# A change to a kernel

A Trainium2 kernel in Tile. Each change is traced through the code before it is run; then its result is given, and at the end why.

## The reference

~~~python
import jax, jax.numpy as jnp
from jax import lax
import numpy as np
D_MODEL = 1024
BATCH = 1
SEQ = 1024
DEPTH = 1
CHUNK = 128
GM_GROUPS = 8
GM_WIDTH = 512
GM_GROUP_DIM = GM_WIDTH // GM_GROUPS
N_HEADS = 8
N_KV_HEADS = 2
HEAD_DIM = 64
Q_PER_KV = N_HEADS // N_KV_HEADS
Q_WIDTH = N_HEADS * HEAD_DIM
KV_WIDTH = N_KV_HEADS * HEAD_DIM
WINDOW = 128
BLOCK = 128
N_BRANCH = 2
D_FF = ((-(-8 * D_MODEL // 3) + 255) // 256) * 256
IN_WIDTH = 2 * GM_WIDTH + Q_WIDTH + 2 * KV_WIDTH + N_BRANCH * D_MODEL
N_MOD = 6
EPS = 1e-6
NEG_INF = -1e30
kernel_name = "hybrid_gmlp_swa_alibi_adaln_encoder"
def rmsnorm(x, gain):
    xf = x.astype(jnp.float32)
    y = xf * lax.rsqrt(jnp.mean(xf * xf, axis=-1, keepdims=True) + EPS)
    return (y * gain.astype(jnp.float32)).astype(x.dtype)
def alibi_slopes():
    h = jnp.arange(1, N_HEADS + 1, dtype=jnp.float32)
    return jnp.exp2(-8.0 * h / N_HEADS)
def gmlp_branch(u, v, v_gain, w_s, b_s):
    b, s, _ = u.shape
    u = jax.nn.gelu(u)
    v = rmsnorm(jax.nn.gelu(v), v_gain)
    v = v.reshape(b, s // CHUNK, CHUNK, GM_GROUPS, GM_GROUP_DIM)
    mixed = jnp.einsum('gts,bnsgc->bntgc', w_s, v) + b_s.T[None, None, :, :, None]
    return u * mixed.reshape(b, s, GM_WIDTH)
def window_attention_branch(q, k, v, q_gain, k_gain, sink):
    b, s, _ = q.shape
    nb = s // BLOCK
    q = rmsnorm(q.reshape(b, s, N_HEADS, HEAD_DIM), q_gain)
    k = rmsnorm(k.reshape(b, s, N_KV_HEADS, HEAD_DIM), k_gain)
    v = v.reshape(b, s, N_KV_HEADS, HEAD_DIM)
    qb = q.reshape(b, nb, BLOCK, N_KV_HEADS, Q_PER_KV, HEAD_DIM)
    def band(t):
        tp = jnp.pad(t, ((0, 0), (BLOCK, BLOCK), (0, 0), (0, 0)))
        tp = tp.reshape(b, nb + 2, BLOCK, N_KV_HEADS, HEAD_DIM)
        return jnp.concatenate([tp[:, :-2], tp[:, 1:-1], tp[:, 2:]], axis=2)
    kb, vb = band(k), band(v)
    logits = jnp.einsum('bnqkgd,bnskd->bnkgqs', qb, kb).astype(jnp.float32) * (HEAD_DIM ** -0.5)
    qi = jnp.arange(BLOCK)[:, None]
    kj = jnp.arange(3 * BLOCK)[None, :]
    dist = jnp.abs(kj - BLOCK - qi)
    kpos = jnp.arange(nb)[:, None] * BLOCK - BLOCK + jnp.arange(3 * BLOCK)[None, :]
    valid = (dist <= WINDOW)[None] & ((kpos >= 0) & (kpos < s))[:, None, :]
    slopes = alibi_slopes().reshape(N_KV_HEADS, Q_PER_KV)
    bias = -slopes[:, :, None, None] * dist.astype(jnp.float32)[None, None]
    logits = jnp.where(valid[None, :, None, None], logits + bias[None, None], NEG_INF)
    sink_logit = jnp.broadcast_to(
        sink.astype(jnp.float32).reshape(1, 1, N_KV_HEADS, Q_PER_KV, 1, 1),
        logits.shape[:-1] + (1,))
    probs = jax.nn.softmax(jnp.concatenate([logits, sink_logit], axis=-1), axis=-1)[..., :-1]
    out = jnp.einsum('bnkgqs,bnskd->bnqkgd', probs.astype(vb.dtype), vb)
    return out.reshape(b, s, Q_WIDTH)
def hybrid_layer(x, c, w_ada, b_ada, norm1_g, w_in, gm_v_g, gm_w_s, gm_b_s,
                 q_norm_g, k_norm_g, attn_sink, w_a, w_b, w_o, norm2_g,
                 w_ffn_in, w_ffn_out):
    mod = jax.nn.silu(c) @ w_ada + b_ada
    sh1, sc1, gt1, sh2, sc2, gt2 = jnp.split(mod[:, None, :], N_MOD, axis=-1)
    h = rmsnorm(x, norm1_g) * (1.0 + sc1) + sh1
    z = h @ w_in
    cuts = np.cumsum([GM_WIDTH, GM_WIDTH, Q_WIDTH, KV_WIDTH, KV_WIDTH, D_MODEL]).tolist()
    u, v, q, k, va, gate_a, gate_b = jnp.split(z, cuts, axis=-1)
    a_out = gmlp_branch(u, v, gm_v_g, gm_w_s, gm_b_s) @ w_a
    b_out = window_attention_branch(q, k, va, q_norm_g, k_norm_g, attn_sink) @ w_b
    merged = jax.nn.sigmoid(gate_a) * a_out + jax.nn.sigmoid(gate_b) * b_out
    x = x + gt1 * (merged @ w_o)
    h2 = rmsnorm(x, norm2_g) * (1.0 + sc2) + sh2
    f_gate, f_up = jnp.split(h2 @ w_ffn_in, 2, axis=-1)
    x = x + gt2 * ((jax.nn.silu(f_gate) * f_up) @ w_ffn_out)
    return x
def setup_inputs(seed: int = 0) -> dict:
    key = jax.random.key(seed)
    ks = jax.random.split(key, 20)
    f32 = jnp.float32
    def nrm(k, shape, scale):
        return jax.random.normal(k, shape, f32) * scale
    def gain(k, shape):
        return 1.0 + 0.02 * jax.random.normal(k, shape, f32)
    L, D = DEPTH, D_MODEL
    return {
        "x": nrm(ks[0], (BATCH, SEQ, D), 1.0),
        "c": nrm(ks[1], (BATCH, D), 1.0),
        "w_ada": nrm(ks[2], (L, D, N_MOD * D), 0.5 * D ** -0.5),
        "b_ada": nrm(ks[3], (L, N_MOD * D), 0.02),
        "norm1_g": gain(ks[4], (L, D)),
        "w_in": nrm(ks[5], (L, D, IN_WIDTH), D ** -0.5),
        "gm_v_g": gain(ks[6], (L, GM_WIDTH)),
        "gm_w_s": nrm(ks[7], (L, GM_GROUPS, CHUNK, CHUNK), CHUNK ** -0.5),
        "gm_b_s": gain(ks[8], (L, GM_GROUPS, CHUNK)),
        "q_norm_g": gain(ks[9], (L, HEAD_DIM)),
        "k_norm_g": gain(ks[10], (L, HEAD_DIM)),
        "attn_sink": nrm(ks[11], (L, N_HEADS), 0.5),
        "w_a": nrm(ks[12], (L, GM_WIDTH, D), GM_WIDTH ** -0.5),
        "w_b": nrm(ks[13], (L, Q_WIDTH, D), Q_WIDTH ** -0.5),
        "w_o": nrm(ks[14], (L, D, D), D ** -0.5),
        "norm2_g": gain(ks[15], (L, D)),
        "w_ffn_in": nrm(ks[16], (L, D, 2 * D_FF), D ** -0.5),
        "w_ffn_out": nrm(ks[17], (L, D_FF, D), D_FF ** -0.5),
    }
def reference(x, c, w_ada, b_ada, norm1_g, w_in, gm_v_g, gm_w_s, gm_b_s,
              q_norm_g, k_norm_g, attn_sink, w_a, w_b, w_o, norm2_g,
              w_ffn_in, w_ffn_out):
    for l in range(DEPTH):
        x = hybrid_layer(x, c, w_ada[l], b_ada[l], norm1_g[l], w_in[l], gm_v_g[l],
                         gm_w_s[l], gm_b_s[l], q_norm_g[l], k_norm_g[l], attn_sink[l],
                         w_a[l], w_b[l], w_o[l], norm2_g[l], w_ffn_in[l], w_ffn_out[l])
    return x
_drawn_inputs = setup_inputs
def setup_inputs(seed=0):
    import zlib
    import numpy as np
    out = dict(_drawn_inputs(seed))
    spreads = {}
    factors = {'b_ada': 2.792,
     'norm1_g': 8.0,
     'gm_v_g': 8.0,
     'gm_b_s': 8.0,
     'q_norm_g': 8.0,
     'k_norm_g': 8.0,
     'attn_sink': 8.0,
     'norm2_g': 8.0}
    for name, (base, spread) in spreads.items():
        noise = np.random.default_rng([zlib.crc32(name.encode()), seed]).standard_normal(out[name].shape)
        drawn = base * np.exp(spread * noise) if base else spread * noise
        out[name] = __import__('jax').numpy.asarray(drawn.astype(out[name].dtype))
    for name, factor in factors.items():
        out[name] = (out[name] * factor).astype(out[name].dtype)
    return out
~~~

## The kernel

This version passes the check below. Parts that the changes do not touch are left out, as marked.

~~~python
from contextlib import ExitStack
import concourse.bass as bass
import concourse.tile as tile
from concourse import mybir
from concourse.masks import make_identity
from concourse._compat import with_exitstack
F32 = mybir.dt.float32
F32R = mybir.dt.float32r
BF16 = mybir.dt.bfloat16
AF = mybir.ActivationFunctionType
ALU = mybir.AluOpType
AX = mybir.AxisListType
PSUM = bass.MemoryType.PSUM
P = 128
D = 1024
S = 1024
KT = D // P
HALF = 512
NT = HALF // P
NB = S // P
GW = 512
GROUPS = 8
HD = 64
NH = 8
NKV = 2
QPK = NH // NKV
DFF = 2816
NF = DFF // P
EPS = 1e-6
NEG = -1e30
UNIT = 1024
@with_exitstack
def kernel_body(
# ... lines 34 to 60 stand in the diff
    outT: bass.AP,
):
    nc = tc.nc
    V, A, G, T = nc.vector, nc.scalar, nc.gpsimd, nc.tensor
    pool = lambda name, bufs=1, **kw: tc.tile_pool(name=name, bufs=bufs, **kw)
    const = ctx.enter_context(pool("const"))
# ... lines 67 to 73 stand in the diff
    n_names = [0]
    def nm(s):
        n_names[0] += 1
        return f"{s}_{n_names[0]}"
    def mm_bank():
        return psum.tile([P, 512], F32, tag="mm", name=nm("mm"))
    def at_bank():
# ... lines 81 to 86 stand in the diff
        )
    def hid():
        return hpool.tile([P, 2048], F32R, tag="h", name=nm("h")).rearrange(
            "p (a b) -> p a b", a=4
# ... lines 91 to 99 stand in the diff
        h = wpool.tile([P, UNIT], F32R, tag="wh", name=nm("wh"))
        l = wpool.tile([P, UNIT], F32R, tag="wl", name=nm("wl"))
        A.copy(h, r)
        (eng or V).tensor_tensor(l, r, h.bitcast(F32), op=ALU.subtract)
        return h, l
    def mm3(out, a, b, first, last):
        T.matmul(out, a[0], b[0], start=first, stop=False)
        T.matmul(out, a[0], b[1], start=False, stop=False)
        T.matmul(out, a[1], b[0], start=False, stop=last)
    def mm3t(out, a, b, first, last):
        T.matmul(out, a[0], b[0], start=first, stop=False)
        T.matmul(out, a[0], b[1], start=False, stop=False)
        T.matmul(out, a[1], b[0], start=False, stop=last)
    ident = const.tile([P, P], F32, tag="ident", name="ident")
    make_identity(nc, ident)
    identr = const.tile([P, P], F32R, tag="identr", name="identr")
# ... lines 116 to 139 stand in the diff
        )
        o = mod[:, col : col + 1]
        if gain is None:
            V.tensor_tensor(o, acc_mod[:, col : col + 1], bada[:, col : col + 1], op=ALU.add)
        else:
            V.scalar_tensor_tensor(
# ... lines 146 to 170 stand in the diff
               allow_small_or_imprecise_dtypes=True)
        V.tensor_scalar(d1[:, :384], d0[:, :384], -1.0, None, op0=ALU.mult)
        V.tensor_tensor(d0[:, :384], d0[:, :384], d1[:, :384], op=ALU.max)
        V.tensor_scalar(d1[:, :384], d0[:, :384], float(P), NEG, op0=ALU.is_gt, op1=ALU.mult)
        for h in range(NH):
            V.scalar_tensor_tensor(
                out=bias[:, h, :], in0=d0[:, :384], scalar=-(2.0 ** -(h + 1)),
# ... lines 178 to 193 stand in the diff
            ident.unsqueeze(1).to_broadcast([P, n, P]),
            r[:, :n].unsqueeze(2).to_broadcast([P, n, P]),
            op=ALU.mult,
# ... lines 197 to 205 stand in the diff
        else:
# ... lines 207 to 218 stand in the diff
        (eng or V).tensor_tensor(dl, src, dh.bitcast(F32), op=ALU.subtract)
    def kv_post(i, ps, vts):
        kk = small.tile([P, P], F32, tag="kk", name=nm("kk"), bufs=2)
        A.activation(kk, ps[:, :P], AF.Square)
        ms = sm(2, "kms")
        V.tensor_reduce(out=ms, in_=kk.rearrange("p (h d) -> p h d", d=HD), axis=AX.X, op=ALU.add)
# ... lines 225 to 231 stand in the diff
                in1=gqk, op0=ALU.mult, op1=ALU.mult,
            )
        V.tensor_copy(kd[:, :, 1, :], kd[:, :, 0, :])
        vt = attp.tile([P, 2, P], F32R, tag="vt", name=nm("vt"), bufs=5)
        split(ps[:, P : 2 * P], vt[:, 0, :], vt[:, 1, :])
        vts[i] = vt
        pt = at_bank()
        for h in range(NKV):
            T.transpose(pt[:, h * P : (h + 1) * P], kd[:, h].rearrange("p a b -> p (a b)"), ident)
        src = pt[:, : NKV * P].rearrange("p (h t) -> p h t", t=P)
        cols = slice(i * P, (i + 1) * P)
        A.copy(kbuf[:, 0, :, cols], src)
        V.tensor_tensor(kbuf[:, 1, :, cols], src, kbuf[:, 0, :, cols].bitcast(F32), op=ALU.subtract)
    def q_post(ps, qdst):
        qq = tmp()
        A.activation(qq, ps, AF.Square)
        ms = sm(NH, "qms")
        V.tensor_reduce(out=ms, in_=qq.rearrange("p (h d) -> p h d", d=HD), axis=AX.X, op=ALU.add)
        V.tensor_scalar(ms, ms, 1.0 / HD, EPS, op0=ALU.mult, op1=ALU.add)
        r = sm(NH, "qrs")
        G.tensor_tensor(r, ms, nhalf[:, :NH], op=ALU.pow)
        V.tensor_tensor(
            qq.rearrange("p (h d) -> p h d", d=HD), ps.rearrange("p (h d) -> p h d", d=HD),
# ... lines 255 to 328 stand in the diff
        + [(SH2 + i, None) for i in range(8)]
        + [(GT2 + i, None) for i in range(8)]
    )
    def ada_next(n):
# ... lines 333 to 409 stand in the diff
        oH = midt(F32R, 4)
# ... lines 411 to 447 stand in the diff
            for e in range(2):
                g = 2 * gp + e
                wc = slice(g * P, (g + 1) * P)
                pe = pg[:, e * 256 : (e + 1) * 256]
                mm3(pe, (ws[0][:, wc], ws[1][:, wc]), (vH[:, g, :], vL[:, g, :]), True, True)
                uu = ut[:, :, g * HD : (g + 1) * HD]
# ... lines 454 to 457 left out
        for ct in range(4):
            pt = at_bank()
            for t in range(NT):
                T.transpose(pt[:, t * P : (t + 1) * P], ut[:, t, ct * P : (ct + 1) * P], ident)
            split(pt, gH[:, ct, :], gL[:, ct, :])
        mH = [None, None]
        mL = [None, None]
        for d in range(KT):
            if d % 4 == 0:
# ... lines 467 to 512 stand in the diff
                mm3(pw, (wo[0][:, kc], wo[1][:, kc]),
                    (mH[k // 4][:, k % 4, :], mL[k // 4][:, k % 4, :]), k == 0, k == KT - 1)
            x1 = xr if hf == 0 else x1B[d // 4][:, d % 4, :]
            V.scalar_tensor_tensor(out=x1, in0=pw, scalar=mod[:, GT1 + d : GT1 + d + 1], in1=xr,
# ... lines 517 to 538 stand in the diff
        wg = unit(w_gate[f])
        wu = unit(w_up[f])
        for hf in range(2):
            pss = []
            for w in (wg, wu):
                pg = mm_bank()
                for k in range(KT):
                    kc = slice(k * P, (k + 1) * P)
# ... lines 547 to 551 left out
            cols = slice(hf * HALF, (hf + 1) * HALF)
            split(sg, gH[:, sl, cols], gL[:, sl, cols])
    def ffn_out(f0, gH, gL, last):
        ws = [unit(w_out[f0 + e]) for e in range(2)]
        for d in range(KT):
            dc = slice(d * P, (d + 1) * P)
            pos = [at_bank() for _ in range(2)]
            for e in range(2):
# ... lines 560 to 564 left out
                for hf in range(2):
                    cols = slice(hf * HALF, (hf + 1) * HALF)
                    T.matmul(pos[hf], wl[:, dc], gH[:, e, cols], start=False, stop=e == 1)
            for hf in range(2):
                x1 = x1s[hf][d // 4][:, d % 4, :]
                V.scalar_tensor_tensor(out=x1, in0=pos[hf], scalar=mod[:, GT2 + d : GT2 + d + 1],
                                       in1=x1, op0=ALU.mult, op1=ALU.add)
                if last:
                    nc.sync.dma_start(
                        outT[d * P : (d + 1) * P, hf * HALF : (hf + 1) * HALF], x1)
    pend = None
    for f0 in range(0, NF, 2):
        gH = fp.tile([P, 2, S], F32R, tag="gH", name=nm("gH"))
# ... lines 578 to 583 stand in the diff
    ffn_out(*pend, True)
def _layout(inputs):
    import numpy as np
    def ft(w):
        k, n = w.shape
        return w.reshape(k // 128, 128, n // 128, 128).transpose(2, 1, 0, 3).reshape(n // 128, 128, k)
# ... lines 590 to 597 stand in the diff
    x = a["x"][0]
    xt = x.T
# ... lines 600 to 628 stand in the diff
    }
    return {k: np.ascontiguousarray(v) for k, v in out.items()}
def kernel(**inputs):
    import numpy as _np
    import concourse.bacc as _bacc
# ... lines 634 to 638 left out
    for name, a in _layout(inputs).items():
        arrays[f"in_{name}_dram"] = a
        args.append(nc.dram_tensor(f"in_{name}_dram", a.shape, _mybir.dt.from_np(a.dtype), kind="ExternalInput").ap())
    args.append(nc.dram_tensor("out_0_dram", (1024, 1024), _mybir.dt.float32, kind="ExternalOutput").ap())
# ... lines 643 to 647 left out
~~~

## The check

Each version is built for the chip and then run in the instruction-level simulator with its race detector on. The run must end, and the outputs must be finite and agree with the reference within bounds. A version can fail by a data race, a semaphore race, a deadlock, NaN or inf, wrong values, a read of memory that it has not written, or a refusal by the build. The simulator fills memory that was never written with NaN and refuses most reads of bytes that still belong to an earlier tile. Tile gives a tile its slot at its first write; tiles of one tag take their slots in the order in which the code first writes them, while other ready work may be reordered; a deadlock over slots is found when the kernel is built.

## Change 1, to the kernel above

~~~diff
--- before.py
+++ after.py
@@ -34,27 +34,20 @@
     ctx: ExitStack,
     tc: tile.TileContext,
     xT: bass.AP,
-    xTh: bass.AP,
     c: bass.AP,
-    w_ada: bass.AP,
-    b_ada: bass.AP,
-    g1: bass.AP,
+    cols: bass.AP,
+    rowv: bass.AP,
+    w_ada1: bass.AP,
+    w_ada2: bass.AP,
     w_u: bass.AP,
     w_v: bass.AP,
     w_q: bass.AP,
     w_kv: bass.AP,
     w_ga: bass.AP,
     w_gb: bass.AP,
-    v_gain: bass.AP,
     w_s: bass.AP,
-    b_s: bass.AP,
-    q_gain: bass.AP,
-    k_gain: bass.AP,
-    sink: bass.AP,
-    w_a: bass.AP,
-    w_b: bass.AP,
+    w_ab: bass.AP,
     w_o: bass.AP,
-    g2: bass.AP,
     w_gate: bass.AP,
     w_up: bass.AP,
     w_out: bass.AP,
@@ -67,7 +60,7 @@
     wpool = ctx.enter_context(pool("wpool", 3))
     hpool = ctx.enter_context(pool("hpool", 4))
     mid = ctx.enter_context(pool("mid", 8))
-    t2 = ctx.enter_context(pool("t2", 5))
+    t2 = ctx.enter_context(pool("t2", 4))
     small = ctx.enter_context(pool("small", 4))
     dram = ctx.enter_context(tc.tile_pool(name="dram", bufs=1, space=bass.MemoryType.DRAM))
     psum = ctx.enter_context(pool("psum", 4, space=PSUM))
@@ -81,6 +74,8 @@
         return psum.tile([P, 512], F32, tag="at", name=nm("at"))
     def tmp(dt=F32):
         return t2.tile([P, 512], dt, tag="t2", name=nm("t2"))
+    def stream(tag):
+        return t2.tile([P, 512], F32, tag=tag, name=nm(tag), bufs=2)
     def midt(dt, shape):
         return mid.tile([P, 2048], dt, tag="mid", name=nm("mid")).rearrange(
             "p (a b) -> p a b", a=shape
@@ -91,9 +86,13 @@
         )
     def sm(n, name):
         return small.tile([P, n], F32, tag=name, name=nm(name))
+    def load(dst, src):
+        tc.keep_in_program_order(nc.sync.dma_start(dst, src))
+    def store(dst, src):
+        nc.gpsimd.dma_start(dst, src)
     def raw_unit(src):
         r = wpool.tile([P, UNIT], F32, tag="raw", name=nm("raw"))
-        nc.sync.dma_start(r, src)
+        load(r, src)
         return r
     def unit(src, eng=None):
         r = raw_unit(src)
@@ -116,24 +115,27 @@
     V.tensor_copy(identr, ident)
     ones = const.tile([P, P], F32, tag="ones", name="ones")
     V.memset(ones, 1.0)
+    zeros = const.tile([P, P], F32R, tag="zeros", name="zeros")
+    V.tensor_scalar(zeros, ones, 0.0, None, op0=ALU.mult)
     nhalf = const.tile([P, 16], F32, tag="nhalf", name="nhalf")
     V.memset(nhalf, -0.5)
+    cc = const.tile([P, 72], F32, tag="cc", name="cc")
+    bada, g1c, g2c, bsT = cc[:, :48], cc[:, 48:56], cc[:, 56:64], cc[:, 64:72]
+    badap = const.tile([P, 48], F32, tag="badap", name="badap")
     silu_c = const.tile([P, D], F32, tag="silu_c", name="silu_c")
-    nc.scalar.dma_start(silu_c, c.partition_broadcast(P))
-    A.activation(silu_c, silu_c, AF.Silu)
-    bada = const.tile([P, 48], F32, tag="bada", name="bada")
-    nc.scalar.dma_start(bada, b_ada)
-    g1c = const.tile([P, KT], F32, tag="g1c", name="g1c")
-    nc.scalar.dma_start(g1c, g1)
-    g2c = const.tile([P, KT], F32, tag="g2c", name="g2c")
-    nc.scalar.dma_start(g2c, g2)
-    badap = const.tile([P, 48], F32, tag="badap", name="badap")
-    V.tensor_scalar(badap, bada, 1.0, None, op0=ALU.add)
+    def silu_cond():
+        crow = wpool.tile([P, UNIT], F32, tag="raw", name="crow")[0:1, :]
+        load(crow, c.unsqueeze(0))
+        load(cc, cols)
+        V.tensor_scalar(badap, bada, 1.0, None, op0=ALU.add)
+        for i in range(2):
+            pc = at_bank()
+            T.matmul(pc, ones[0:1, :], crow[:, i * 512 : (i + 1) * 512], start=True, stop=True)
+            A.activation(silu_c[:, i * 512 : (i + 1) * 512], pc, AF.Silu)
     mod = const.tile([P, 48], F32, tag="mod", name="mod")
     acc_mod = const.tile([P, 48], F32, tag="acc_mod", name="acc_mod")
     SH1, SC1, GT1, SH2, SC2, GT2 = (8 * i for i in range(6))
-    def ada(col, gain=None):
-        r = raw_unit(w_ada[col])
+    def ada(r, col, gain=None):
         V.scalar_tensor_tensor(
             out=r, in0=r, scalar=1.0, in1=silu_c, op0=ALU.mult, op1=ALU.mult,
             accum_out=acc_mod[:, col : col + 1],
@@ -146,25 +148,26 @@
                 out=o, in0=acc_mod[:, col : col + 1], scalar=badap[:, col : col + 1],
                 in1=gain, op0=ALU.add, op1=ALU.mult,
             )
+    def ada_pair(k):
+        r = midt(F32, 2)
+        load(r.rearrange("p a b -> p (a b)"), w_ada1[k])
+        ada(r[:, 0, :], SC1 + k, g1c[:, k : k + 1])
+        ada(r[:, 1, :], SH1 + k)
     x1d = dram.tile([D, HALF], F32, tag="x1d", name="x1d")
     apool_ctx = ExitStack()
     apool = apool_ctx.enter_context(pool("apool"))
     attp = apool_ctx.enter_context(pool("attp", 6))
-    vgain = apool.tile([P, GW], F32, tag="vgain", name="vgain")
-    nc.scalar.dma_start(vgain, v_gain.partition_broadcast(P))
-    gq = apool.tile([P, HD], F32, tag="gq", name="gq")
-    nc.scalar.dma_start(gq, q_gain.partition_broadcast(P))
-    gk = apool.tile([P, HD], F32, tag="gk", name="gk")
-    nc.scalar.dma_start(gk, k_gain.partition_broadcast(P))
+    rows = apool.tile([P, GW + 2 * HD + NH], F32, tag="rows", name="rows")
+    vgain, gq, gk = rows[:, :GW], rows[:, GW : GW + HD], rows[:, GW + HD : GW + 2 * HD]
+    sinkb = rows[:, GW + 2 * HD :]
     gqk = apool.tile([P, HD], F32, tag="gqk", name="gqk")
-    V.scalar_tensor_tensor(out=gqk, in0=gq, scalar=HD ** -0.5, in1=gk, op0=ALU.mult, op1=ALU.mult)
-    bsT = apool.tile([P, GROUPS], F32, tag="bsT", name="bsT")
-    nc.scalar.dma_start(bsT, b_s)
-    sinkb = apool.tile([P, NH], F32, tag="sinkb", name="sinkb")
-    nc.scalar.dma_start(sinkb, sink.partition_broadcast(P))
     nsink = apool.tile([P, NH], F32, tag="nsink", name="nsink")
-    V.tensor_scalar(nsink, sinkb, -1.0, None, op0=ALU.mult)
     bias = apool.tile([P, NH, 384], BF16, tag="bias", name="bias")
+    def attention_constants():
+        load(rows, rowv.partition_broadcast(P))
+        tc.keep_in_program_order(V.scalar_tensor_tensor(
+            out=gqk, in0=gq, scalar=HD ** -0.5, in1=gk, op0=ALU.mult, op1=ALU.mult))
+        V.tensor_scalar(nsink, sinkb, -1.0, None, op0=ALU.mult)
     def build_bias():
         d0, d1 = tmp(), tmp()
         G.iota(d0[:, :384], pattern=[[1, 384]], base=-P, channel_multiplier=-1,
@@ -178,16 +181,20 @@
                 in1=d1[:, :384], op0=ALU.mult, op1=ALU.add,
             )
     kbuf = apool.tile([P, 2, NKV, 5 * P], F32R, tag="kbuf", name="kbuf")
-    def row_rstd(ss, n, inv):
-        pt = at_bank()
-        for i in range(n):
-            T.transpose(pt[:, i * P : (i + 1) * P], ss[:, i * P : (i + 1) * P], ident)
-        ms = sm(4, "ms")
-        V.tensor_reduce(out=ms[:, :n], in_=pt[:, : n * P].rearrange("p (i t) -> p i t", t=P),
-                        axis=AX.X, op=ALU.add)
-        r = sm(4, "rs")
-        V.tensor_scalar(ms[:, :n], ms[:, :n], inv, EPS, op0=ALU.mult, op1=ALU.add)
+    def col_rstd(ss, n, r):
+        ms = sm(5, "ms")
+        for lo in range(0, n, 4):
+            m = min(4, n - lo)
+            pt = at_bank()
+            for i in range(m):
+                c = (lo + i) * P
+                T.transpose(pt[:, i * P : (i + 1) * P], ss[:, c : c + P], ident)
+            V.tensor_reduce(out=ms[:, lo : lo + m],
+                            in_=pt[:, : m * P].rearrange("p (i t) -> p i t", t=P),
+                            axis=AX.X, op=ALU.add)
+        V.tensor_scalar(ms[:, :n], ms[:, :n], 1.0 / D, EPS, op0=ALU.mult, op1=ALU.add)
         G.tensor_tensor(r[:, :n], ms[:, :n], nhalf[:, :n], op=ALU.pow)
+    def spread(r, n):
         dg = tmp()
         V.tensor_tensor(
             dg[:, : n * P].rearrange("p (i t) -> p i t", t=P),
@@ -197,9 +204,10 @@
         )
         bc = at_bank()
         T.matmul(bc[:, : n * P], ones, dg[:, : n * P], start=True, stop=True)
-        rb = tmp()
-        A.copy(rb[:, : n * P], bc[:, : n * P])
-        return rb
+        return bc[:, : n * P]
+    def ss_tile():
+        return small.tile([P, 640], F32, tag="ss", name=nm("ss"), bufs=1)
+    rcol = [const.tile([P, 5], F32, tag=f"rcol{i}", name=f"rcol{i}") for i in range(4)]
     def sumsq(src, first, ss):
         if first:
             A.activation(ss, src, AF.Square)
@@ -207,12 +215,12 @@
             q = tmp()
             A.activation(q, src, AF.Square)
             V.tensor_tensor(ss, ss, q, op=ALU.add)
-    def modulate(src, rb, k, sc, sh, hH, hL):
-        xr = tmp()
-        V.scalar_tensor_tensor(out=xr, in0=src, scalar=mod[:, sc + k : sc + k + 1], in1=rb,
+    def modulate(src, rb, k, sc, sh, hH, hL, dst=None):
+        x, src = src, src if dst is None else dst
+        V.scalar_tensor_tensor(out=src, in0=x, scalar=mod[:, sc + k : sc + k + 1], in1=rb,
                                op0=ALU.mult, op1=ALU.mult)
-        A.activation(hH, xr, AF.Identity, bias=mod[:, sh + k : sh + k + 1])
-        V.scalar_tensor_tensor(out=hL, in0=xr, scalar=mod[:, sh + k : sh + k + 1],
+        A.activation(hH, src, AF.Identity, bias=mod[:, sh + k : sh + k + 1])
+        V.scalar_tensor_tensor(out=hL, in0=src, scalar=mod[:, sh + k : sh + k + 1],
                                in1=hH.bitcast(F32), op0=ALU.add, op1=ALU.subtract)
     def split(src, dh, dl, eng=None):
         A.copy(dh, src)
@@ -225,7 +233,7 @@
         V.tensor_scalar(ms, ms, 1.0 / HD, EPS, op0=ALU.mult, op1=ALU.add)
         r = sm(2, "krs")
         G.tensor_tensor(r, ms, nhalf[:, :2], op=ALU.pow)
-        kd = small.tile([P, NKV, 2, HD], F32, tag="kd", name=nm("kd"), bufs=2)
+        kd = small.tile([P, NKV, 2, HD], F32, tag="kd", name=nm("kd"), bufs=1)
         for h in range(NKV):
             V.scalar_tensor_tensor(
                 out=kd[:, h, 0, :], in0=ps[:, h * HD : (h + 1) * HD], scalar=r[:, h : h + 1],
@@ -255,74 +263,77 @@
             r.unsqueeze(2).to_broadcast([P, NH, HD]), op=ALU.mult,
         )
         q3 = qq.rearrange("p (h d) -> p h d", d=HD)
-        qhl = attp.tile([P, NH, 2, HD], F32R, tag="qhl", name=nm("qhl"), bufs=1)
-        A.copy(qhl[:, :, 0, :], q3)
-        V.tensor_tensor(qhl[:, :, 1, :], q3, qhl[:, :, 0, :].bitcast(F32), op=ALU.subtract)
         for g in range(2):
+            qg = q3[:, g * 4 : g * 4 + 4, :]
+            qhl = attp.tile([P, 512], F32R, tag="pt", name=nm("qhl"), bufs=6)
+            q4 = qhl.rearrange("p (h a d) -> p h a d", a=2, d=HD)
+            A.copy(q4[:, :, 0, :], qg)
+            V.tensor_tensor(q4[:, :, 1, :], qg, q4[:, :, 0, :].bitcast(F32), op=ALU.subtract)
             pt = at_bank()
             for j in range(4):
                 T.transpose(pt[:, j * P : (j + 1) * P].bitcast(F32R),
-                            qhl[:, g * 4 + j].rearrange("p a b -> p (a b)"), identr)
+                            qhl[:, j * P : (j + 1) * P], identr)
             A.copy(qdst[:, g * 4 : g * 4 + 4, :], pt.rearrange("p (h t) -> p h t", t=P))
-    def attention(b, i, koff, qs, vts, oH, oL):
+    def window(b, koff):
         lo = max(b - 1, 0)
         hi = min(b + 1, NB - 1)
-        nsb = hi - lo + 1
+        return lo - koff, hi - lo + 1, (lo - b + 1) * P
+    def scores(b, koff, kv, qs):
+        lo, nsb, c0 = window(b, koff)
         n = nsb * P
-        c0 = (lo - b + 1) * P
-        kc = slice((lo - koff) * P, (lo - koff) * P + n)
-        for kv in range(NKV):
-            mx = sm(QPK, "mx")
-            lbs = []
+        kc = slice(lo * P, lo * P + n)
+        mx = sm(QPK, "mx")
+        lbs = []
+        for j in range(QPK):
+            h = kv * QPK + j
+            ps = at_bank()
+            T.matmul(ps[:, :n], qs[:, h, :], kbuf[:, 0, kv, kc], start=True, stop=False)
+            T.matmul(ps[:, :n], qs[:, h, :], kbuf[:, 1, kv, kc], start=False, stop=True)
+            lb = attp.tile([P, 384], F32, tag="lb", name=nm("lb"), bufs=7)
+            V.tensor_tensor_reduce(
+                out=lb[:, :n], in0=ps[:, :n], in1=bias[:, h, c0 : c0 + n], op0=ALU.add,
+                op1=ALU.max, scale=1.0, scalar=-3.0e38, accum_out=mx[:, j : j + 1],
+            )
+            lbs.append(lb)
+        hs = slice(kv * QPK, (kv + 1) * QPK)
+        nmx = sm(QPK, "nmx")
+        V.scalar_tensor_tensor(out=nmx, in0=mx, scalar=-1.0, in1=nsink[:, hs],
+                               op0=ALU.mult, op1=ALU.min)
+        es = sm(QPK, "es")
+        V.tensor_tensor(es, sinkb[:, hs], nmx, op=ALU.add)
+        den = sm(QPK, "den")
+        for j in range(QPK):
+            A.activation(lbs[j][:, :n], lbs[j][:, :n], AF.Exp, bias=nmx[:, j : j + 1],
+                         accum_out=den[:, j : j + 1])
+        A.activation(es, es, AF.Exp)
+        V.tensor_tensor(den, den, es, op=ALU.add)
+        V.reciprocal(den, den)
+        for j in range(QPK):
+            V.tensor_scalar(lbs[j][:, :n], lbs[j][:, :n], den[:, j : j + 1], None, op0=ALU.mult)
+        return lbs
+    def values(b, koff, kv, lbs, vts, i, oH, oL):
+        lo, nsb, _ = window(b, koff)
+        pts = []
+        for sb in range(nsb):
+            pt = at_bank()
             for j in range(QPK):
-                h = kv * QPK + j
-                ps = at_bank()
-                T.matmul(ps[:, :n], qs[:, h, :], kbuf[:, 0, kv, kc], start=True, stop=False)
-                T.matmul(ps[:, :n], qs[:, h, :], kbuf[:, 1, kv, kc], start=False, stop=True)
-                lb = attp.tile([P, 384], F32, tag="lb", name=nm("lb"), bufs=7)
-                V.tensor_tensor_reduce(
-                    out=lb[:, :n], in0=ps[:, :n], in1=bias[:, h, c0 : c0 + n], op0=ALU.add,
-                    op1=ALU.max, scale=1.0, scalar=-3.0e38, accum_out=mx[:, j : j + 1],
-                )
-                lbs.append(lb)
-            hs = slice(kv * QPK, (kv + 1) * QPK)
-            nmx = sm(QPK, "nmx")
-            V.scalar_tensor_tensor(out=nmx, in0=mx, scalar=-1.0, in1=nsink[:, hs],
-                                   op0=ALU.mult, op1=ALU.min)
-            es = sm(QPK, "es")
-            V.tensor_tensor(es, sinkb[:, hs], nmx, op=ALU.add)
-            A.activation(es, es, AF.Exp)
-            den = sm(QPK, "den")
-            for j in range(QPK):
-                A.activation(lbs[j][:, :n], lbs[j][:, :n], AF.Exp, bias=nmx[:, j : j + 1],
-                             accum_out=den[:, j : j + 1])
-            V.tensor_tensor(den, den, es, op=ALU.add)
-            V.reciprocal(den, den)
-            for j in range(QPK):
-                V.tensor_scalar(lbs[j][:, :n], lbs[j][:, :n], den[:, j : j + 1], None,
-                                op0=ALU.mult)
-            pts = []
-            for sb in range(nsb):
-                pt = at_bank()
-                for j in range(QPK):
-                    T.transpose(pt[:, j * P : (j + 1) * P], lbs[j][:, sb * P : (sb + 1) * P], ident)
-                pH = attp.tile([P, 512], F32R, tag="pt", name=nm("pH"), bufs=6)
-                pL = attp.tile([P, 512], F32R, tag="pt", name=nm("pL"), bufs=6)
-                split(pt, pH, pL)
-                pts.append((pH, pL))
-            po = at_bank()
-            for sb in range(nsb):
-                vt = vts[lo + sb - koff]
-                mm3(po, (vt[:, 0, :], vt[:, 1, :]), pts[sb], sb == 0, sb == nsb - 1)
-            rows = slice(kv * HD, (kv + 1) * HD)
-            src = po[rows, :].rearrange("p (j t) -> p j t", t=P)
-            cols = slice(i * P, (i + 1) * P)
-            split(src, oH[rows, :, cols], oL[rows, :, cols])
-    build_bias()
+                T.transpose(pt[:, j * P : (j + 1) * P], lbs[j][:, sb * P : (sb + 1) * P], ident)
+            pH = attp.tile([P, 512], F32R, tag="pt", name=nm("pH"), bufs=6)
+            pL = attp.tile([P, 512], F32R, tag="pt", name=nm("pL"), bufs=6)
+            split(pt, pH, pL)
+            pts.append((pH, pL))
+        po = at_bank()
+        for sb in range(nsb):
+            vt = vts[lo + sb]
+            mm3(po, (vt[:, 0, :], vt[:, 1, :]), pts[sb], sb == 0, sb == nsb - 1)
+        rows = slice(kv * HD, (kv + 1) * HD)
+        src = po[rows, :].rearrange("p (j t) -> p j t", t=P)
+        cols = slice(i * P, (i + 1) * P)
+        split(src, oH[rows, :, cols], oL[rows, :, cols])
     halo_v = {}
-    ss1 = [None, None]
     x1B = []
     h2 = [None, None]
+    h_next = []
     ada_queue = (
         [(GT1 + i, None) for i in range(8)]
         + [(SC2 + i, g2c[:, i : i + 1]) for i in range(8)]
@@ -333,77 +344,116 @@
         for _ in range(n):
             if ada_queue:
                 col, gain = ada_queue.pop(0)
-                ada(col, gain)
+                ada(raw_unit(w_ada2[col - GT1]), col, gain)
+    def x_rows(hf, k):
+        return xT[k * P : (k + 1) * P, hf * HALF : (hf + 1) * HALF]
     def half(hf):
         base = hf * NT
         koff = 0 if hf == 0 else NT - 1
-        xt = [midt(F32, 4) for _ in range(2)]
-        ss = tmp()
-        for q in range(2):
-            nc.sync.dma_start(xt[q].rearrange("p a b -> p (a b)"), xT[hf, q])
-            for k in range(4):
-                sumsq(xt[q][:, k, :], q == 0 and k == 0, ss)
-        rb = row_rstd(ss, NT, 1.0 / D)
-        hH = [hid(), hid()]
-        hL = [hid(), hid()]
         if hf == 0:
-            xh = midt(F32, 16)
+            xt = [midt(F32, 1) for _ in range(3)]
+            xt = [x[:, 0, : 3 * 640].rearrange("p (k t) -> p k t", t=640) for x in xt]
             hl4 = midt(F32R, 16)
-        wq, wk = {}, {}
+            acc = None
+            ss = ss_tile()
+            for j in range(3):
+                n = min(3, KT - 3 * j)
+                load(xt[j][:, :n, :],
+                     xT[3 * j * P : (3 * j + n) * P, :640].rearrange("(k p) t -> p k t", p=P))
+            for j in range(3):
+                n = min(3, KT - 3 * j)
+                sqt = midt(F32, 1)[:, 0, : 3 * 640].rearrange("p (k t) -> p k t", t=640)
+                A.activation(sqt[:, :n, :], xt[j][:, :n, :], AF.Square)
+                for k in range(n):
+                    if acc is not None:
+                        V.tensor_tensor(ss, acc, sqt[:, k, :], op=ALU.add)
+                    acc = ss if acc is not None else sqt[:, k, :]
+                if j == 1:
+                    silu_cond()
+            col_rstd(ss, NT + 1, rcol[0])
+            rb4p = spread(rcol[0][:, NT : NT + 1], 1)
+            rb4 = tmp()[:, :P]
+            A.copy(rb4, rb4p)
+            rb = spread(rcol[hf], NT)
+            hH = [hid(), hid()]
+            hL = [hid(), hid()]
+        else:
+            hH, hL = h_next
+        nkv = NT + 1 - 2 * hf
         qps = [mm_bank() for _ in range(NT)]
-        kps = [at_bank() for _ in range(NT - hf)]
+        kbk = [at_bank() for _ in range(3)]
+        if hf == 0:
+            ada_pair(0)
+            wq0 = unit(w_q[0], G)
+            kps = [kbk[t // 2][:, (t % 2) * 256 : (t % 2 + 1) * 256] for t in range(nkv)]
+            for t in range(2):
+                T.matmul(kbk[t], zeros, wq0[0][:, :512], start=True, stop=False)
+        else:
+            kps = [kbk[t][:, :256] for t in range(nkv)]
         for k in range(KT):
             if hf == 0:
-                ada(SC1 + k, g1c[:, k : k + 1])
-                ada(SH1 + k)
-            modulate(xt[k // 4][:, k % 4, :], rb, k, SC1, SH1, hH[k // 4][:, k % 4, :],
-                     hL[k // 4][:, k % 4, :])
-            if k % 2 == 0:
-                wq = unit(w_q[k // 2])
+                if k < KT - 1:
+                    ada_pair(k + 1)
+                xk = xt[k // 3][:, k % 3, :HALF]
+                x4 = xt[k // 3][:, k % 3, HALF:]
+                modulate(xk, rb, k, SC1, SH1, hH[k // 4][:, k % 4, :], hL[k // 4][:, k % 4, :])
+                modulate(x4, rb4, k, SC1, SH1, hl4[:, k, :], hl4[:, KT + k, :])
+            if k == 0 and hf == 0:
+                wq = wq0
+            elif k % 2 == 0:
+                wq = unit(w_q[k // 2], G)
             if k % 4 == 0:
-                wk = unit(w_kv[k // 4])
+                wk = unit(w_kv[k // 4], G)
+            sts = []
             for t in range(NT):
                 cols = slice(t * P, (t + 1) * P)
-                st = (hH[k // 4][:, k % 4, cols], hL[k // 4][:, k % 4, cols])
+                sts.append((hH[k // 4][:, k % 4, cols], hL[k // 4][:, k % 4, cols]))
                 o = (k % 2) * 512
-                mm3t(qps[t], st, (wq[0][:, o : o + 512], wq[1][:, o : o + 512]), k == 0, k == KT - 1)
-                if t >= hf:
-                    o = (k % 4) * 256
-                    mm3t(kps[t - hf][:, :256], st, (wk[0][:, o : o + 256], wk[1][:, o : o + 256]),
-                         k == 0, k == KT - 1)
+                mm3t(qps[t], sts[t], (wq[0][:, o : o + 512], wq[1][:, o : o + 512]), k == 0,
+                     k == KT - 1)
+            if hf == 0:
+                sts.append((hl4[:, k, :], hl4[:, KT + k, :]))
+            else:
+                sts = sts[1:]
+            o = (k % 4) * 256
+            for t in range(nkv):
+                mm3t(kps[t], sts[t], (wk[0][:, o : o + 256], wk[1][:, o : o + 256]),
+                     k == 0 and not (hf == 0 and t < 4),
+                     k == KT - 1 and not (hf == 0 and t in (0, 2)))
+        if hf == 0:
+            attention_constants()
+            build_bias()
         vts = {}
         if hf == 1:
             G.tensor_copy(kbuf[:, :, :, 0 : 2 * P], kbuf[:, :, :, 3 * P : 5 * P].bitcast(F32))
             vts[0], vts[1] = halo_v[3], halo_v[4]
         qs = [midt(F32R, 16), midt(F32R, 16)]
-        for t in range(NT - hf):
-            kv_post(t + 2 * hf, kps[t], vts)
+        kraw = []
+        for b in range(3):
+            w = 512 if hf == 0 and b < 2 else 256
+            r = attp.tile([P, 512], F32, tag="pt", name=nm("kraw"), bufs=6)
+            (V.tensor_copy if b % 2 else A.copy)(r[:, :w], kbk[b][:, :w])
+            kraw += [r[:, i : i + 256] for i in range(0, w, 256)]
+        qraw = midt(F32, 4)
         for t in range(NT):
-            q_post(qps[t], qs[t // 2][:, (t % 2) * 8 : (t % 2) * 8 + 8, :])
+            (V.tensor_copy if t % 2 else A.copy)(qraw[:, t, :], qps[t])
+        def project(w, ps, ks=range(KT)):
+            for k in ks:
+                if k % 2 == 0:
+                    wu = unit(w[k // 2], G)
+                o = (k % 2) * 512
+                for t in range(NT):
+                    cols = slice(t * P, (t + 1) * P)
+                    mm3t(ps[t], (hH[k // 4][:, k % 4, cols], hL[k // 4][:, k % 4, cols]),
+                         (wu[0][:, o : o + 512], wu[1][:, o : o + 512]), k == 0, k == KT - 1)
+        vps = [mm_bank() for _ in range(NT)]
+        project(w_v, vps, range(0, 4))
+        for t in range(nkv):
+            kv_post(t + 2 * hf, kraw[t], vts)
         if hf == 0:
-            nc.sync.dma_start(xh.rearrange("p a b -> p (a b)")[:, : KT * P], xTh)
-            xh3 = xh[:, :KT, :]
-            sq = xh[:, KT:, :]
-            A.activation(sq, xh3, AF.Square)
-            s4 = tmp()
-            V.tensor_reduce(out=s4[:, :P], in_=sq.rearrange("p k t -> p t k"), axis=AX.X, op=ALU.add)
-            r4 = row_rstd(s4, 1, 1.0 / D)
-            for k in range(KT):
-                V.scalar_tensor_tensor(out=xh3[:, k, :], in0=xh3[:, k, :],
-                                       scalar=mod[:, SC1 + k : SC1 + k + 1], in1=r4[:, :P],
-                                       op0=ALU.mult, op1=ALU.mult)
-            V.tensor_tensor(xh3, xh3, mod[:, SH1 : SH1 + KT].unsqueeze(2).to_broadcast([P, KT, P]),
-                            op=ALU.add)
-            split(xh3, hl4[:, :KT, :], hl4[:, KT:, :])
-            k4 = at_bank()
-            for k in range(KT):
-                if k % 4 == 0:
-                    wk = unit(w_kv[k // 4])
-                o = (k % 4) * 256
-                mm3t(k4[:, :256], (hl4[:, k, :], hl4[:, KT + k, :]),
-                     (wk[0][:, o : o + 256], wk[1][:, o : o + 256]), k == 0, k == KT - 1)
-            kv_post(NT, k4, vts)
             halo_v.update(vts)
+        for t in range(NT):
+            q_post(qraw[:, t, :], qs[t // 2][:, (t % 2) * 8 : (t % 2) * 8 + 8, :])
         vH = midt(F32R, GROUPS)
         vL = midt(F32R, GROUPS)
         ut = midt(F32, NT)
@@ -411,37 +461,30 @@
         oL = midt(F32R, 4)
         gH = midt(F32R, 4)
         gL = midt(F32R, 4)
-        def project(w, ps):
-            for k in range(KT):
-                if k % 2 == 0:
-                    wu = unit(w[k // 2], G)
-                o = (k % 2) * 512
-                for t in range(NT):
-                    cols = slice(t * P, (t + 1) * P)
-                    mm3t(ps[t], (hH[k // 4][:, k % 4, cols], hL[k // 4][:, k % 4, cols]),
-                         (wu[0][:, o : o + 512], wu[1][:, o : o + 512]), k == 0, k == KT - 1)
-        def att(i):
-            attention(base + i, i, koff, qs[i // 2][:, (i % 2) * 8 : (i % 2) * 8 + 8, :], vts, oH, oL)
-        att(0)
-        att(1)
-        ps = [mm_bank() for _ in range(NT)]
-        project(w_v, ps)
+        held = None
+        for i in range(NT):
+            for kv in range(NKV):
+                lbs = scores(base + i, koff, kv, qs[i // 2][:, (i % 2) * 8 : (i % 2) * 8 + 8, :])
+                if held is not None:
+                    values(*held)
+                held = (base + i, koff, kv, lbs, vts, i, oH, oL)
+        values(*held)
+        ps = vps
+        project(w_v, ps, range(4, KT))
         for t in range(NT):
-            vg, jk = tmp(), tmp()
+            vg = tmp()
             A.activation(vg, ps[t], AF.Gelu_apprx_tanh)
             r = sm(1, "vr")
-            A.activation(jk, vg, AF.Square, accum_out=r)
+            A.activation(ps[t], vg, AF.Square, accum_out=r)
             V.tensor_scalar(r, r, 1.0 / GW, EPS, op0=ALU.mult, op1=ALU.add)
             G.tensor_tensor(r, r, nhalf[:, :1], op=ALU.pow)
             V.scalar_tensor_tensor(out=vg, in0=vg, scalar=r, in1=vgain, op0=ALU.mult, op1=ALU.mult)
             cs = slice(t * HD, (t + 1) * HD)
             split(vg.rearrange("p (g d) -> p g d", d=HD), vH[:, :, cs], vL[:, :, cs])
-        att(2)
         ps = [mm_bank() for _ in range(NT)]
         project(w_u, ps)
         for t in range(NT):
             A.activation(ut[:, t, :], ps[t], AF.Gelu_apprx_tanh)
-        att(3)
         ws = unit(w_s)
         for gp in range(GROUPS // 2):
             pg = at_bank()
@@ -467,46 +510,46 @@
                 mH[d // 4] = midt(F32R, 4)
                 mL[d // 4] = midt(F32R, 4)
             ms = []
-            for (wg, wbr, br, nme) in ((w_ga, w_a, (gH, gL), "a"), (w_gb, w_b, (oH, oL), "b")):
-                if d % 2 == 0:
-                    if nme == "a":
-                        wA = unit(wbr[d // 2], G)
-                    else:
-                        wB = unit(wbr[d // 2], G)
-                wbu = wA if nme == "a" else wB
-                wgu = unit(wg[d])
+            wg1 = unit(w_ga[d])
+            wab = unit(w_ab[d], G)
+            wg2 = unit(w_gb[d])
+            for (wg, o, br) in ((wg1, 0, (gH, gL)), (wg2, 512, (oH, oL))):
                 pg = mm_bank()
                 for k in range(KT):
                     kc = slice(k * P, (k + 1) * P)
-                    mm3(pg, (wgu[0][:, kc], wgu[1][:, kc]),
+                    mm3(pg, (wg[0][:, kc], wg[1][:, kc]),
                         (hH[k // 4][:, k % 4, :], hL[k // 4][:, k % 4, :]), k == 0, k == KT - 1)
                 sg = tmp()
                 A.activation(sg, pg, AF.Sigmoid)
                 pb = mm_bank()
                 for k in range(4):
-                    o = (d % 2) * 512 + k * P
-                    mm3(pb, (wbu[0][:, o : o + P], wbu[1][:, o : o + P]),
+                    kc = slice(o + k * P, o + (k + 1) * P)
+                    mm3(pb, (wab[0][:, kc], wab[1][:, kc]),
                         (br[0][:, k, :], br[1][:, k, :]), k == 0, k == 3)
                 V.tensor_tensor(sg, sg, pb, op=ALU.mult)
                 ms.append(sg)
             G.tensor_tensor(ms[0], ms[0], ms[1], op=ALU.add)
             split(ms[0], mH[d // 4][:, d % 4, :], mL[d // 4][:, d % 4, :])
-            ada_next(1 if hf == 0 else 2)
+            ada_next(2)
+            if hf == 0:
+                xk = stream("hs")
+                load(xk, x_rows(1, d))
+                if d == 0:
+                    ssn = ss_tile()[:, :HALF]
+                sumsq(xk, d == 0, ssn)
+        if hf == 0:
+            col_rstd(ssn, NT, rcol[1])
+            rb = spread(rcol[1], NT)
+            h_next.extend([[hid(), hid()], [hid(), hid()]])
         if hf == 1:
-            rbA = row_rstd(ss1[0], NT, 1.0 / D)
+            rbA = spread(rcol[2], NT)
             h2[0] = ([hid(), hid()], [hid(), hid()])
-            for k in range(KT):
-                xa = tmp()
-                nc.sync.dma_start(xa, x1d[k * P : (k + 1) * P, :])
-                modulate(xa, rbA, k, SC2, SH2, h2[0][0][k // 4][:, k % 4, :],
-                         h2[0][1][k // 4][:, k % 4, :])
             x1B.extend([midt(F32, 4), midt(F32, 4)])
-        ss = const.tile([P, 512], F32, tag=f"ss1_{hf}", name=f"ss1_{hf}")
-        ss1[hf] = ss
+        ss = ss_tile()[:, :HALF]
         for d in range(KT):
             wo = unit(w_o[d])
-            xr = tmp()
-            nc.sync.dma_start(xr, xT[hf, d // 4][:, (d % 4) * 512 : (d % 4 + 1) * 512])
+            xr = stream("xs")
+            load(xr, x_rows(hf, d))
             pw = mm_bank()
             for k in range(KT):
                 kc = slice(k * P, (k + 1) * P)
@@ -517,22 +560,33 @@
                                    op0=ALU.mult, op1=ALU.add)
             sumsq(x1, d == 0, ss)
             if hf == 0:
-                nc.sync.dma_start(x1d[d * P : (d + 1) * P, :], x1)
-                ada_next(1)
+                store(x1d[d * P : (d + 1) * P, :], x1)
+            xk = stream("hs")
+            if hf == 0:
+                load(xk, x_rows(1, d))
+                modulate(xk, rb, d, SC1, SH1, h_next[0][d // 4][:, d % 4, :],
+                         h_next[1][d // 4][:, d % 4, :])
+            else:
+                load(xk, x1d[d * P : (d + 1) * P, :])
+                modulate(xk, rbA, d, SC2, SH2, h2[0][0][d // 4][:, d % 4, :],
+                         h2[0][1][d // 4][:, d % 4, :])
+        col_rstd(ss, NT, rcol[2 + hf])
     half(0)
     half(1)
     ada_next(99)
     apool_ctx.close()
     fp = ctx.enter_context(pool("ffn", 2))
-    rbB = row_rstd(ss1[1], NT, 1.0 / D)
+    rbB = spread(rcol[3], NT)
     h2[1] = ([midt(F32R, 4), midt(F32R, 4)], [midt(F32R, 4), midt(F32R, 4)])
     for k in range(KT):
         modulate(x1B[k // 4][:, k % 4, :], rbB, k, SC2, SH2, h2[1][0][k // 4][:, k % 4, :],
-                 h2[1][1][k // 4][:, k % 4, :])
-    x1A = [midt(F32, 4), midt(F32, 4)]
-    for q in range(2):
-        nc.sync.dma_start(x1A[q], x1d[q * HALF : (q + 1) * HALF, :].rearrange("(a p) t -> p a t", p=P))
-    x1s = (x1A, x1B)
+                 h2[1][1][k // 4][:, k % 4, :], tmp())
+    x1s = [None, x1B]
+    def load_x1A():
+        x1A = [midt(F32, 4), midt(F32, 4)]
+        for q in range(2):
+            load(x1A[q], x1d[q * HALF : (q + 1) * HALF, :].rearrange("(a p) t -> p a t", p=P))
+        x1s[0] = x1A
     def h2s(hf, k):
         return h2[hf][0][k // 4][:, k % 4, :], h2[hf][1][k // 4][:, k % 4, :]
     def ffn_in(f, gH, gL, sl):
@@ -578,6 +632,8 @@
         gL = fp.tile([P, 2, S], F32R, tag="gL", name=nm("gL"))
         for e in range(2):
             ffn_in(f0 + e, gH, gL, e)
+            if f0 == 0 and e == 0:
+                load_x1A()
             if e == 0 and pend is not None:
                 ffn_out(*pend, False)
         pend = (f0, gH, gL)
@@ -590,8 +646,6 @@
     def tm(w, kk):
         k, n = w.shape
         return w.reshape(k // 128 // kk, kk, 128, n).transpose(0, 2, 1, 3).reshape(-1, 128, kk * n)
-    def pair(w):
-        return w.reshape(4, 128, 4, 2, 128).transpose(2, 1, 3, 0, 4).reshape(4, 128, 1024)
     def col(v):
         return v.reshape(-1, 128).T
     a = {k: np.asarray(v) for k, v in inputs.items()}
@@ -600,29 +654,25 @@
     w_in = a["w_in"][0]
     w_b = a["w_b"][0].reshape(2, 4, 64, 1024).transpose(1, 0, 2, 3).reshape(512, 1024)
     w_f = a["w_ffn_in"][0]
+    ada = a["w_ada"][0].T.reshape(6, 8, 128, 1024)
     out = {
-        "xT": xt.reshape(2, 4, 128, 2, 512).transpose(3, 0, 2, 1, 4).reshape(2, 2, 128, 2048),
-        "xTh": xt[:, 512:640].reshape(8, 128, 128).transpose(1, 0, 2).reshape(128, 1024),
+        "xT": xt,
         "c": a["c"][0],
-        "w_ada": a["w_ada"][0].T.reshape(48, 128, 1024),
-        "b_ada": col(a["b_ada"][0]),
-        "g1": col(a["norm1_g"][0]),
+        "cols": np.concatenate([col(a["b_ada"][0]), col(a["norm1_g"][0]), col(a["norm2_g"][0]),
+                                a["gm_b_s"][0].T], axis=1),
+        "rowv": np.concatenate([a["gm_v_g"][0], a["q_norm_g"][0], a["k_norm_g"][0],
+                                a["attn_sink"][0]]),
+        "w_ada1": ada[[1, 0]].transpose(1, 2, 0, 3).reshape(8, 128, 2048),
+        "w_ada2": ada[2:].reshape(32, 128, 1024),
         "w_u": tm(w_in[:, 0:512], 2),
         "w_v": tm(w_in[:, 512:1024], 2),
         "w_q": tm(w_in[:, 1024:1536], 2),
         "w_kv": tm(w_in[:, 1536:1792], 4),
         "w_ga": ft(w_in[:, 1792:2816]),
         "w_gb": ft(w_in[:, 2816:3840]),
-        "v_gain": a["gm_v_g"][0],
         "w_s": a["gm_w_s"][0].transpose(2, 0, 1).reshape(128, 1024),
-        "b_s": a["gm_b_s"][0].T,
-        "q_gain": a["q_norm_g"][0],
-        "k_gain": a["k_norm_g"][0],
-        "sink": a["attn_sink"][0],
-        "w_a": pair(a["w_a"][0]),
-        "w_b": pair(w_b),
+        "w_ab": np.concatenate([ft(a["w_a"][0]), ft(w_b)], axis=2),
         "w_o": ft(a["w_o"][0]),
-        "g2": col(a["norm2_g"][0]),
         "w_gate": ft(w_f[:, :2816]),
         "w_up": ft(w_f[:, 2816:]),
         "w_out": a["w_ffn_out"][0].reshape(22, 128, 1024),
~~~

### Trace

1. Hunks in order.
- Arguments: `cols`, `rowv`, `w_ada1`, `w_ada2`, `w_ab` replace earlier inputs.
- Pools: tag `t2` goes 5→4; new tags `hs` and `xs`, 2 slots each; `load` keeps sync DMAs in program order; `store` uses gpsimd.
- Constants: `zeros`, `cc`, `silu_cond`, `ada_pair`, `rows`, `attention_constants`.
- Norms: `col_rstd`, `spread` (returns a PSUM view), `ss` (1 slot), `rcol`; `modulate` in place.
- `kd` 2→1; `qhl` moves into tag `pt`.
- Attention splits into `scores`/`values`, with tag `lb` at 7.
- `half`: 640-column input, five K/V results in three banks, early `vps`, `kraw`, `qraw`.
- Gates use `w_ab`; the next half is normalised during `w_o`; `load_x1A` moves; host layout changes.

2. Layout against arguments. The dict order `xT, c, cols, rowv, w_ada1, w_ada2, w_u … w_s, w_ab, w_o, w_gate, w_up, w_out` equals the signature. `cols` is 48+8+8+8 = 72 wide, as `cc`. `rowv` is 512+64+64+8 = 648, as `rows`. `ada[[1, 0]].transpose(1, 2, 0, 3)` gives scale in the first 1024 columns and shift in the second, matching `ada(r[:, 0, :], SC1 + k, …)`. `w_ada2[col - GT1]` starts at chunk 2, and GT1 is 16 = 2·8. `ft(w_a)` is (8,128,512), so `w_ab` is (8,128,1024) and offset 512 selects w_b. These agree.

3. Name shadowing. `cols` and `rows` are rebound only inside nested functions (`kv_post`, `half`, `values`), and `c` inside `col_rstd`. `silu_cond` and `attention_constants` close over the outer names. No mix-up.

4. First norm. Loads j=0,1,2 carry 3,3,2 feature tiles of 640 tokens; a `midt` holds 2048 ≥ 1920. At j=0,k=0 `acc` becomes `sqt[:,0,:]`; at k=1 `ss = acc + sqt[:,1,:]`; thereafter `ss` accumulates, the last being j=2,k=1. Nothing unwritten is read. `col_rstd(ss, 5, …)` makes m=4 then m=1, and `ms` has 5 columns. `spread` forms ones × diag(r), so each partition receives r[t].

5. Conditioning. `crow` is partition 0, loaded before the K=1 matmul; both 512-column halves write `silu_c`. `cc` and `badap` are written in the same call at j=1, before `ada_pair(0)`. At trip k the pair k+1 is prefetched, so `mod` for k exists before `modulate`. Writes precede reads.

6. PSUM tag `at`, 4 banks. `rb` stays in a bank as an operand. Does the k loop run out? `rb4p` is copied to `rb4`; live are `rb` and three `kbk`, exactly 4, and the loop takes no other `at` bank. `rb` is last read at k=7, and `kraw` copies release `kbk`. `modulate` gives one PSUM tensor, `rb`, with SBUF `src`; the Trainium skill's PSUM page allows at most one PSUM tensor input on VectorE. During `w_o`, `rb` or `rbA` is the only long-lived `at` bank. Closed.

7. Two accumulation groups in one bank. For hf=0, t=0,1 share `kbk[0]` and t=2,3 share `kbk[1]`. The skill's PSUM page warns that a second `first_mm` clears the first group's bits. Here `T.matmul(kbk[t], zeros, wq0[0][:, :512], start=True, stop=False)` writes all 512 columns with zero, and `k == 0 and not (hf == 0 and t < 4)` suppresses every later start there. All bits are set over data 0, so later matmuls add. t=4 has its own bank and starts at k=0. The weights are finite, so zero times weight is zero. At k=7, t=0 and t=2 leave stop off and t=1, t=3 close the bank; the page says last_mm has no observable effect. For hf=1 three results take three banks with ordinary starts. Values are right.

8. K/V indices. Half 0 `kraw` order is t0,t1 | t2,t3 | t4, widths 512,512,256. In half 1 `sts[1:]` are blocks 5,6,7, placed at `t + 2*hf` = 2,3,4; slots 0,1 are blocks 3,4 with koff=3. `window` returns `lo - koff`, used directly in `kc` and `vts[lo + sb]`; `c0` uses the unsubtracted lo. For b=4: lo=3, index 0, nsb 3, c0=0. For b=7: lo=6, index 3, nsb 2, reaching column 640. For b=0: c0=128, nsb 2. All inside.

9. Tag `lb`, 7 slots. `scores` for pair n+1 precedes `values(*held)` for pair n, so 4+4 = 8 tiles are wanted. Does lb number 8 deadlock? It needs the release of lb 1, whose last readers are the transposes in `values` for pair 0. Those need pair 0's scores, `at` banks and `pt` slots, none produced from lb 8. In tag `at`, pair 1's fourth `ps` comes first and is written by a matmul needing no `lb`; it then holds one bank, leaving three for `pt` and `po` in turn. Within `values`, `pts` takes at most 3·2 = 6 `pt` slots, while earlier `kraw` and `qhl` are already consumable. First writes in one tag are ordered and other ready work may move, so the transposes run, lb 1 frees, and lb 8 follows. The wait resolves; it costs time only.

10. `mm` banks. `qps` are copied to `qraw`, then `vps` takes all four and stays partial (k=0..3) through attention. Nothing between uses `mm`; `project(w_v, ps, range(4, KT))` reloads at k=4, adds, and stops at 7. The Square output goes back to `ps[t]` as fp32, legal for ScalarE.

11. Tag `mid`, 8 slots. Start: 3 `xt`, 3 `sqt`, then pair tiles and `hl4`, with `sqt` released early. Later: `qraw, qs0, qs1, oH, oL, vH, vL, ut` = 8, then `gH, gL` reuse `qraw, qs0`, and four m-tiles reuse `qs1, vH, vL, ut`. In the FFN: `x1B` 2 + `h2[1]` 4 + `x1A` 2 = 8, all to the end. It fits exactly, with `x1A` taking slots freed by half 1's m-tiles.

12. Other tags. `h`: the 4 `h_next` tiles are first written in `w_o`, after the gates' last read; likewise `h2[0]`. `wh`/`wl`: gates hold `wg1, wab, wg2` = 3 of 3. `ss`: each use ends in `col_rstd` before the next first write. `vt`: five, then three reuse blocks 0..2. `t2` at 4: `rb4` plus `dg`, or two `sg` plus `q`. Ordered loads wait on releases by earlier code. Where `keep_in_program_order` is implemented is not printed, so nothing is concluded from it.

13. Modulation data. The queue order is GT1, SC2, SH2, GT2; 16 per half. GT1 is complete before half 0's `w_o`; SH2 before half 1's `rbA` modulation. `x1d` rows are stored by gpsimd in half 0 and read in half 1 as a Tile DRAM tile, so that dependency is tracked. In the FFN, `modulate(..., tmp())` leaves `x1B` intact for the residual.

14. SBUF sum. Pools in bytes: wpool 36864, hpool 32768, mid 65536, t2 8·2048 = 16384, const about 7200, apool 19264, attp 12288+10752+5120 = 28160, small about 5888. Total 212064, against about 208 KiB. Delta against the passing version: `t2` +6144, `ss` +2560, `kd` −1024, `qhl` −4096, `rs` −128, const −3424, `bsT` −32; the sum is 0. No growth.

15. Weighing. The riskiest accesses are the shared K/V banks, closed by the `zeros` start, and lb 8, closed by the independence of the held transposes. What remains is slot-schedule risk and the unprinted builder call. The forecast is a pass.

Verdict before the run: it passes the check (chance of passing: 77 in 100).

### Result

The version passed the check.

## Why change 1 passed

A near version gave wrong values:

~~~text
output 0 (1, 1024, 1024): relative error 2.546e-01 (under 2e-2 is asked for); farthest at (0, 784, 232): -50.09482955932617 for -169.56983947753906
~~~

From that version to this one:

~~~diff
--- before.py
+++ after.py
@@ -216,6 +216,7 @@
             A.activation(q, src, AF.Square)
             V.tensor_tensor(ss, ss, q, op=ALU.add)
-    def modulate(src, rb, k, sc, sh, hH, hL):
-        V.scalar_tensor_tensor(out=src, in0=src, scalar=mod[:, sc + k : sc + k + 1], in1=rb,
+    def modulate(src, rb, k, sc, sh, hH, hL, dst=None):
+        x, src = src, src if dst is None else dst
+        V.scalar_tensor_tensor(out=src, in0=x, scalar=mod[:, sc + k : sc + k + 1], in1=rb,
                                op0=ALU.mult, op1=ALU.mult)
         A.activation(hH, src, AF.Identity, bias=mod[:, sh + k : sh + k + 1])
@@ -580,5 +581,5 @@
     for k in range(KT):
         modulate(x1B[k // 4][:, k % 4, :], rbB, k, SC2, SH2, h2[1][0][k // 4][:, k % 4, :],
-                 h2[1][1][k // 4][:, k % 4, :])
+                 h2[1][1][k // 4][:, k % 4, :], tmp())
     x1s = [None, x1B]
     def load_x1A():
~~~

One place to break was `modulate`, which now writes over its input by default and is still called on `x1B`, which is also the second half's residual. The rule comes from the code: `x1s = [None, x1B]`, and `ffn_out` both scales `pos[hf]` and adds it with `in1=x1`, where `x1` is a slice of `x1s[hf]`. So those tiles must still hold the unnormalised sum after the second norm.

The line that keeps this right is the last argument in `h2[1][1][k // 4][:, k % 4, :], tmp())`. With it, `x, src = src, src if dst is None else dst` reads `x1B` as `x` and writes the product into scratch.

The near version had `out=src, in0=src` and no scratch. It overwrote every `x1B` slice with x1 times scale times rstd, and the FFN result was added to that. The message fits: the values are finite, the relative error is 2.546e-01, and the farthest point is token 784, which lies in the second half (512 to 1023). The first half's residual is reloaded by `load_x1A` from `x1d`, so this fault does not reach it.

The other in-place calls are safe: they work on `stream("hs")` copies or on `xt`, and `w_o` loads its own `xr`.

The trace in hindsight. The deciding step is 13: "`modulate(..., tmp())` leaves `x1B` intact for the residual". Step 15 did not rank it, naming the `zeros` start and lb 8 as the riskiest; the near version shows that the scratch argument matters as much.

Step 3 is incomplete: "rebound only inside nested functions (`kv_post`, `half`, `values`)" omits `project`, `ffn_in` and `ffn_out`, which also bind `cols`. All are nested, so its conclusion holds.

Step 14 recounts to 212064 bytes and a growth of 0.

Step 12 left `keep_in_program_order` unseen; step 9 rested on the scheduler moving ready transposes ahead. The pass settles that this version builds without a slot deadlock and that its shared K/V banks give right values in the simulator; no chip run is shown.

To carry over. When a helper is changed to write its result over its input, list every later reader of each caller's input; a tile that is also the residual needs a separate destination.
